# Start-up reorder: S5 parameter loads moved to the scalar queue, first-norm squares moved earlier, rotation and softplus set-up moved into the first mixer

A Trainium2 kernel in raw Bass, reviewed for correctness before it was run.

## The reference

~~~python
import math
import jax
import jax.numpy as jnp
from jax import lax
import numpy as np
D_MODEL = 1024
BATCH = 1
SEQ = 512
DEPTH = 2
N_META = 16
S5_WIDTH = 512
S5_GROUP = 16
S5_GROUPS = S5_WIDTH // S5_GROUP
S5_STATE = 64
DT_MIN = 1e-3
DT_MAX = 1e-1
LRU_WIDTH = 512
LRU_HEADS = 8
LRU_HEAD_DIM = LRU_WIDTH // LRU_HEADS
CONV_WIDTH = 4
LRU_C = 8.0
N_BRANCH = 2
D_IN = S5_WIDTH + 2 * LRU_WIDTH + N_BRANCH * D_MODEL
DENSE_FF = 3 * D_MODEL
N_EXPERTS = 8
TOP_K = 2
EXPERT_FF = 3 * D_MODEL // 2
MOE_BLOCK = 256
N_DENSE = (DEPTH + 1) // 2
N_MOE = DEPTH // 2
EPS = 1e-6
kernel_name = "hybrid_s5_rglru_gated_moe_trunk"
def rmsnorm(x, g):
    x32 = x.astype(jnp.float32)
    y = x32 * lax.rsqrt(jnp.mean(x32 * x32, axis=-1, keepdims=True) + EPS)
    return (y * g.astype(jnp.float32)).astype(x.dtype)
def _complex_linear_combine(left, right):
    a1r, a1i, b1r, b1i = left
    a2r, a2i, b2r, b2i = right
    return (a2r * a1r - a2i * a1i,
            a2r * a1i + a2i * a1r,
            a2r * b1r - a2i * b1i + b2r,
            a2r * b1i + a2i * b1r + b2i)
def _real_linear_combine(left, right):
    a1, b1 = left
    a2, b2 = right
    return (a1 * a2, a2 * b1 + b2)
def s5_branch(u, lam_re, lam_im, log_dt, b_re, b_im, c_re, c_im, d_skip, w_glu, b_glu):
    f32 = jnp.float32
    bsz, t, _ = u.shape
    u32 = u.astype(f32)
    ug = u32.reshape(bsz, t, S5_GROUPS, S5_GROUP)
    lr = lam_re.astype(f32)
    li = lam_im.astype(f32)
    dt = jnp.exp(log_dt.astype(f32))[:, None]
    mag = jnp.exp(lr * dt)
    ab_re = mag * jnp.cos(li * dt)
    ab_im = mag * jnp.sin(li * dt)
    den = lr * lr + li * li
    num_re = ab_re - 1.0
    coef_re = (num_re * lr + ab_im * li) / den
    coef_im = (ab_im * lr - num_re * li) / den
    br = b_re.astype(f32)
    bi = b_im.astype(f32)
    bb_re = coef_re[..., None] * br - coef_im[..., None] * bi
    bb_im = coef_re[..., None] * bi + coef_im[..., None] * br
    bu_re = jnp.einsum('btgh,gph->btgp', ug, bb_re)
    bu_im = jnp.einsum('btgh,gph->btgp', ug, bb_im)
    a_re = jnp.broadcast_to(ab_re, bu_re.shape)
    a_im = jnp.broadcast_to(ab_im, bu_re.shape)
    _, _, s_re, s_im = lax.associative_scan(
        _complex_linear_combine, (a_re, a_im, bu_re, bu_im), axis=1)
    y = (jnp.einsum('btgp,ghp->btgh', s_re, c_re.astype(f32))
         - jnp.einsum('btgp,ghp->btgh', s_im, c_im.astype(f32)))
    y = y.reshape(bsz, t, S5_WIDTH) + d_skip.astype(f32) * u32
    y = jax.nn.gelu(y).astype(u.dtype)
    return y * jax.nn.sigmoid(y @ w_glu + b_glu)
def rglru_branch(xb, gate_in, conv_w, conv_b, w_r, b_r, w_i, b_i, lam):
    f32 = jnp.float32
    bsz, t, c = xb.shape
    xc = lax.conv_general_dilated(
        xb, conv_w[:, None, :], window_strides=(1,), padding=[(CONV_WIDTH - 1, 0)],
        dimension_numbers=('NWC', 'WIO', 'NWC'), feature_group_count=c) + conv_b
    x32 = xc.astype(f32)
    xh = x32.reshape(bsz, t, LRU_HEADS, LRU_HEAD_DIM)
    r = jax.nn.sigmoid(jnp.einsum('btnh,nhk->btnk', xh, w_r.astype(f32)).reshape(bsz, t, c)
                       + b_r.astype(f32))
    i = jax.nn.sigmoid(jnp.einsum('btnh,nhk->btnk', xh, w_i.astype(f32)).reshape(bsz, t, c)
                       + b_i.astype(f32))
    log_a = -LRU_C * r * jax.nn.softplus(-lam.astype(f32))
    a = jnp.exp(log_a)
    mult = jnp.sqrt(-jnp.expm1(2.0 * log_a))
    b = mult * (i * x32)
    _, h = lax.associative_scan(_real_linear_combine, (a, b), axis=1)
    return (h * jax.nn.gelu(gate_in.astype(f32))).astype(xb.dtype)
def swiglu(h, w_gate, w_up, w_down):
    return (jax.nn.silu(h @ w_gate) * (h @ w_up)) @ w_down
def moe_swiglu(x2d, router_w, router_b, w_gate, w_up, w_down):
    n, d = x2d.shape
    logits = (x2d @ router_w).astype(jnp.float32) + router_b.astype(jnp.float32)
    top_val, top_idx = lax.top_k(logits, TOP_K)
    gates = jax.nn.softmax(top_val, axis=-1)
    nk = n * TOP_K
    flat_e = top_idx.reshape(nk)
    flat_tok = jnp.arange(nk, dtype=jnp.int32) // TOP_K
    flat_g = gates.reshape(nk)
    order = jnp.argsort(flat_e, stable=True)
    sorted_e = flat_e[order]
    counts = jnp.bincount(flat_e, length=N_EXPERTS)
    padded = ((counts + MOE_BLOCK - 1) // MOE_BLOCK) * MOE_BLOCK
    cum_pad = jnp.cumsum(padded)
    pad_start = cum_pad - padded
    start = jnp.cumsum(counts) - counts
    rank = jnp.arange(nk, dtype=jnp.int32) - start[sorted_e]
    dest = pad_start[sorted_e] + rank
    n_blocks = -(-nk // MOE_BLOCK) + N_EXPERTS
    n_slots = n_blocks * MOE_BLOCK
    slot_tok = jnp.full((n_slots,), n, dtype=jnp.int32).at[dest].set(flat_tok[order])
    slot_gate = jnp.zeros((n_slots,), jnp.float32).at[dest].set(flat_g[order])
    block_start = jnp.arange(n_blocks, dtype=jnp.int32) * MOE_BLOCK
    block_expert = jnp.minimum(jnp.searchsorted(cum_pad, block_start, side='right'),
                               N_EXPERTS - 1).astype(jnp.int32)
    x_pad = jnp.concatenate([x2d, jnp.zeros((1, d), x2d.dtype)], axis=0)
    xs = x_pad[slot_tok].reshape(n_blocks, MOE_BLOCK, d)
    def expert_block(args):
        xb, e = args
        return swiglu(xb, w_gate[e], w_up[e], w_down[e])
    ys = lax.map(expert_block, (xs, block_expert)).reshape(n_slots, d)
    ys = ys * slot_gate[:, None].astype(ys.dtype)
    out = jnp.zeros((n + 1, d), ys.dtype).at[slot_tok].add(ys)
    return out[:n]
def setup_inputs(seed: int = 0) -> dict:
    key = jax.random.key(seed)
    ks = iter(jax.random.split(key, 48))
    f32 = jnp.float32
    def nrm(shape, scale):
        return jax.random.normal(next(ks), shape, f32) * scale
    x = nrm((BATCH, SEQ, D_MODEL), 1.0)
    meta_tokens = nrm((N_META, D_MODEL), 1.0)
    mix_norm = 1.0 + nrm((DEPTH, D_MODEL), 0.01)
    w_in = nrm((DEPTH, D_MODEL, D_IN), D_MODEL ** -0.5)
    merge_bias = nrm((DEPTH, N_BRANCH * D_MODEL), 0.01)
    n_idx = jnp.arange(S5_STATE, dtype=f32)
    s5_lambda_re = -0.5 + nrm((DEPTH, S5_GROUPS, S5_STATE), 0.01)
    s5_lambda_im = math.pi * n_idx + nrm((DEPTH, S5_GROUPS, S5_STATE), 0.01)
    s5_log_dt = jax.random.uniform(next(ks), (DEPTH, S5_GROUPS), f32,
                                   math.log(DT_MIN), math.log(DT_MAX))
    s5_b_re = nrm((DEPTH, S5_GROUPS, S5_STATE, S5_GROUP), (2 * S5_GROUP) ** -0.5)
    s5_b_im = nrm((DEPTH, S5_GROUPS, S5_STATE, S5_GROUP), (2 * S5_GROUP) ** -0.5)
    s5_c_re = nrm((DEPTH, S5_GROUPS, S5_GROUP, S5_STATE), (2 * S5_STATE) ** -0.5)
    s5_c_im = nrm((DEPTH, S5_GROUPS, S5_GROUP, S5_STATE), (2 * S5_STATE) ** -0.5)
    s5_d = nrm((DEPTH, S5_WIDTH), 1.0)
    s5_w_glu = nrm((DEPTH, S5_WIDTH, S5_WIDTH), S5_WIDTH ** -0.5)
    s5_b_glu = nrm((DEPTH, S5_WIDTH), 0.01)
    s5_w_proj = nrm((DEPTH, S5_WIDTH, D_MODEL), S5_WIDTH ** -0.5)
    lru_conv_w = nrm((DEPTH, CONV_WIDTH, LRU_WIDTH), CONV_WIDTH ** -0.5)
    lru_conv_b = nrm((DEPTH, LRU_WIDTH), 0.01)
    lru_w_rgate = nrm((DEPTH, LRU_HEADS, LRU_HEAD_DIM, LRU_HEAD_DIM), LRU_HEAD_DIM ** -0.5)
    lru_b_rgate = nrm((DEPTH, LRU_WIDTH), 0.01)
    lru_w_igate = nrm((DEPTH, LRU_HEADS, LRU_HEAD_DIM, LRU_HEAD_DIM), LRU_HEAD_DIM ** -0.5)
    lru_b_igate = nrm((DEPTH, LRU_WIDTH), 0.01)
    a_c = jax.random.uniform(next(ks), (DEPTH, LRU_WIDTH), f32, 0.9, 0.999)
    s = a_c ** (1.0 / LRU_C)
    lru_lambda = jnp.log(s) - jnp.log1p(-s)
    lru_w_proj = nrm((DEPTH, LRU_WIDTH, D_MODEL), LRU_WIDTH ** -0.5)
    w_out = nrm((DEPTH, D_MODEL, D_MODEL), D_MODEL ** -0.5)
    ffn_norm = 1.0 + nrm((DEPTH, D_MODEL), 0.01)
    dense_w_gate = nrm((N_DENSE, D_MODEL, DENSE_FF), D_MODEL ** -0.5)
    dense_w_up = nrm((N_DENSE, D_MODEL, DENSE_FF), D_MODEL ** -0.5)
    dense_w_down = nrm((N_DENSE, DENSE_FF, D_MODEL), DENSE_FF ** -0.5)
    router_w = nrm((N_MOE, D_MODEL, N_EXPERTS), D_MODEL ** -0.5)
    router_b = nrm((N_MOE, N_EXPERTS), 0.01)
    moe_w_gate = nrm((N_MOE, N_EXPERTS, D_MODEL, EXPERT_FF), D_MODEL ** -0.5)
    moe_w_up = nrm((N_MOE, N_EXPERTS, D_MODEL, EXPERT_FF), D_MODEL ** -0.5)
    moe_w_down = nrm((N_MOE, N_EXPERTS, EXPERT_FF, D_MODEL), EXPERT_FF ** -0.5)
    final_norm = 1.0 + nrm((D_MODEL,), 0.01)
    return {
        "x": x, "meta_tokens": meta_tokens, "mix_norm": mix_norm, "w_in": w_in,
        "merge_bias": merge_bias, "s5_lambda_re": s5_lambda_re, "s5_lambda_im": s5_lambda_im,
        "s5_log_dt": s5_log_dt, "s5_b_re": s5_b_re, "s5_b_im": s5_b_im,
        "s5_c_re": s5_c_re, "s5_c_im": s5_c_im, "s5_d": s5_d, "s5_w_glu": s5_w_glu,
        "s5_b_glu": s5_b_glu, "s5_w_proj": s5_w_proj, "lru_conv_w": lru_conv_w,
        "lru_conv_b": lru_conv_b, "lru_w_rgate": lru_w_rgate, "lru_b_rgate": lru_b_rgate,
        "lru_w_igate": lru_w_igate, "lru_b_igate": lru_b_igate, "lru_lambda": lru_lambda,
        "lru_w_proj": lru_w_proj, "w_out": w_out, "ffn_norm": ffn_norm,
        "dense_w_gate": dense_w_gate, "dense_w_up": dense_w_up, "dense_w_down": dense_w_down,
        "router_w": router_w, "router_b": router_b, "moe_w_gate": moe_w_gate,
        "moe_w_up": moe_w_up, "moe_w_down": moe_w_down, "final_norm": final_norm,
    }
def reference(x, meta_tokens, mix_norm, w_in, merge_bias, s5_lambda_re, s5_lambda_im,
              s5_log_dt, s5_b_re, s5_b_im, s5_c_re, s5_c_im, s5_d, s5_w_glu, s5_b_glu,
              s5_w_proj, lru_conv_w, lru_conv_b, lru_w_rgate, lru_b_rgate, lru_w_igate,
              lru_b_igate, lru_lambda, lru_w_proj, w_out, ffn_norm, dense_w_gate,
              dense_w_up, dense_w_down, router_w, router_b, moe_w_gate, moe_w_up,
              moe_w_down, final_norm):
    bsz = x.shape[0]
    meta = jnp.broadcast_to(meta_tokens[None].astype(x.dtype), (bsz, N_META, D_MODEL))
    hs = jnp.concatenate([meta, x], axis=1)
    t = hs.shape[1]
    o_x = S5_WIDTH
    o_g = S5_WIDTH + LRU_WIDTH
    o_m = S5_WIDTH + 2 * LRU_WIDTH
    for layer in range(DEPTH):
        hn = rmsnorm(hs, mix_norm[layer])
        z = hn @ w_in[layer]
        u_s5 = z[..., :o_x]
        x_lru = z[..., o_x:o_g]
        g_lru = z[..., o_g:o_m]
        gates = jax.nn.sigmoid(z[..., o_m:] + merge_bias[layer]).reshape(
            bsz, t, N_BRANCH, D_MODEL)
        y_a = s5_branch(u_s5, s5_lambda_re[layer], s5_lambda_im[layer], s5_log_dt[layer],
                        s5_b_re[layer], s5_b_im[layer], s5_c_re[layer], s5_c_im[layer],
                        s5_d[layer], s5_w_glu[layer], s5_b_glu[layer]) @ s5_w_proj[layer]
        y_b = rglru_branch(x_lru, g_lru, lru_conv_w[layer], lru_conv_b[layer],
                           lru_w_rgate[layer], lru_b_rgate[layer], lru_w_igate[layer],
                           lru_b_igate[layer], lru_lambda[layer]) @ lru_w_proj[layer]
        y = gates[:, :, 0, :] * y_a + gates[:, :, 1, :] * y_b
        hs = hs + y @ w_out[layer]
        hn = rmsnorm(hs, ffn_norm[layer])
        j = layer // 2
        if layer % 2 == 0:
            hs = hs + swiglu(hn, dense_w_gate[j], dense_w_up[j], dense_w_down[j])
        else:
            f = moe_swiglu(hn.reshape(bsz * t, D_MODEL), router_w[j], router_b[j],
                           moe_w_gate[j], moe_w_up[j], moe_w_down[j])
            hs = hs + f.reshape(bsz, t, D_MODEL)
    return rmsnorm(hs[:, N_META:], final_norm)
_drawn_inputs = setup_inputs
def setup_inputs(seed=0):
    import zlib
    import numpy as np
    out = dict(_drawn_inputs(seed))
    spreads = {}
    factors = {'mix_norm': 4.663,
     'merge_bias': 8.0,
     's5_lambda_re': 64.0,
     's5_b_re': 3.217,
     's5_b_im': 2.943,
     's5_c_re': 2.945,
     's5_b_glu': 64.0,
     'lru_b_rgate': 25.92,
     'lru_b_igate': 8.0,
     'router_b': 25.608,
     'final_norm': 32.335,
     's5_c_im': 3.688,
     'lru_conv_b': 3.188,
     'ffn_norm': 8.0}
    for name, (base, spread) in spreads.items():
        noise = np.random.default_rng([zlib.crc32(name.encode()), seed]).standard_normal(out[name].shape)
        drawn = base * np.exp(spread * noise) if base else spread * noise
        out[name] = jnp.asarray(drawn.astype(out[name].dtype))
    for name, factor in factors.items():
        out[name] = (out[name] * factor).astype(out[name].dtype)
    return out
~~~

## The kernel before

This version passed the check below.

Parts that the change does not touch are left out, as marked.

~~~python
from contextlib import ExitStack
import concourse.bass as bass
from concourse import mybir
F32 = mybir.dt.float32
F32R = mybir.dt.float32r
ALU = mybir.AluOpType
ACT = mybir.ActivationFunctionType
AX_X = mybir.AxisListType.X
P = 128
D = 1024
DK = D // P
META = 16
T = 512 + META
TH = T // 2
LAYERS = 2
W5 = 512
MT = W5 // P
GROUPS, GC, GS = 32, 16, 64
L = P // GC
NC = T // L
GB = 4
NB = GROUPS // GB
PADW = (2 * L - 1) * GC
TAPS = 400
SP2 = LAYERS * GROUPS
FF = 1536
FT = FF // P
EXPERTS = 8
TOK = 88
TB = T // TOK
S = 216
SH = S // 2
WIDTHS = (128, 160, 192, S)
QMAX = -(-T // S) - 1
EXTRA = 2 * T // S
SLOTS = (EXPERTS + EXTRA) * S
ZROWS = 8
U32 = mybir.dt.uint32
EPS = 1e-6
LRU_C = 8.0
UNIT = 8 * P
RING = 3
U_IN = 28
U_GLU = 2
U_MIX = U_IN + U_GLU + 8 + 8
U_FF = 3 * FT
STEP = 6
BODY = 6
SLOT3 = 3
UNITS = LAYERS * U_MIX + (2 + EXPERTS) * U_FF
ACC_MIX, ACC_FF = 28, 16
# ... lines 52 to 56 left out
NCOL = _at
def build(nc, xT, W, cols_d, s5p, s5m, wg, rw, rb, fg, out, hs_d, u_d, y_d, xg_d, yg_d):
    ctx = ExitStack()
    with ctx:
# ... lines 61 to 79 left out
        def sem(name):
            return ctx.enter_context(nc.semaphore(name))
        H = shared(4 * 2 * DK * T)
# ... lines 83 to 92 left out
        FFR = shared(4 * 2 * FT * T)
# ... lines 94 to 129 left out
        LR = shared(4 * (14 * T + T + 3 + 8))
# ... lines 131 to 147 left out
        UU = shared(4 * GROUPS * NC)
# ... lines 149 to 154 left out
        api = place("api", [P, L + 1, SP2])
        sqr = place("sqr", [P, 7, SP2])
        sqi = place("sqi", [P, 7, SP2])
        mag8 = place("mag8", [P, SP2])
        cfr = place("cfr", [P, SP2])
        cfi = place("cfi", [P, SP2])
        sp8 = place("sp8", [P, LAYERS * MT])
        sp8n = place("sp8n", [P, LAYERS * MT])
        spt = [place(f"spt{i}", [P, LAYERS * MT]) for i in range(4)]
        sgn = place("sgn", [P, 2])
# ... lines 165 to 218 left out
        ot = place("ot", [TOK, 2, D], at=f)
        sqt = place("sqt", [TOK, D], at=f)
        assert cursor[0] <= nc.sbuf_usable_end
        acc = ctx.enter_context(nc.psum_tensor("acc", [P, 2, 2, 512], F32))
        side = ctx.enter_context(nc.psum_tensor("side", [P, 4, 512], F32))
        raw_landed = [sem(f"raw_landed{i}") for i in range(RING)]
        hi_ready = [sem(f"hi_ready{i}") for i in range(RING)]
        lo_ready = [sem(f"lo_ready{i}") for i in range(RING)]
        unit_done = [sem(f"unit_done{i}") for i in range(RING)]
        acc_free = [sem(f"acc_free{i}") for i in range(2)]
        x_landed, small_landed = sem("x_landed"), sem("small_landed")
        const_ready = sem("const_ready")
        hs_ready, sq_ready, ss_ready, rms_ready = sem("hs_ready"), sem("sq_ready"), sem("ss_ready"), sem("rms_ready")
        hn_ready, xh_ready, xl_ready = sem("hn_ready"), sem("xh_ready"), sem("xl_ready")
        hs_saved, hs_back = sem("hs_saved"), sem("hs_back")
        prep_act, prep_dve, prep_pool = sem("prep_act"), sem("prep_dve"), sem("prep_pool")
        up_ready, u_out, u_in = sem("up_ready"), sem("u_out"), sem("u_in")
        xp_ready, xc_ready, gg_ready = sem("xp_ready"), sem("xc_ready"), sem("gg_ready")
        gm_done, ri_ready = sem("gm_done"), sem("ri_ready")
        lru_a, lru_t, lru_m, lru_r = sem("lru_a"), sem("lru_t"), sem("lru_m"), sem("lru_r")
        yb_ready, ybh_ready, ybl_ready = sem("yb_ready"), sem("ybh_ready"), sem("ybl_ready")
        gates_ready = sem("gates_ready")
        pb_landed = [sem("pb_landed0"), sem("pb_landed1")]
        wg_landed = sem("wg_landed")
        m1t_ready, tab_ready, c_ready = sem("m1t_ready"), sem("tab_ready"), sem("c_ready")
        taps_done, taps_ready, turn_ready = sem("taps_done"), sem("taps_ready"), sem("turn_ready")
        p1_done, p2_done, p3_done = sem("p1_done"), sem("p2_done"), sem("p3_done")
        m_act, m_dve, m2_ready, rot_ready = sem("m_act"), sem("m_dve"), sem("m2_ready"), sem("rot_ready")
        ys_ready, y_out, y_in = sem("ys_ready"), [sem("y_out0"), sem("y_out1")], sem("y_in")
        y1_ready, y1h_ready, y1l_ready = sem("y1_ready"), sem("y1h_ready"), sem("y1l_ready")
        sg_ready, y2_ready, y2h_ready, y2l_ready = sem("sg_ready"), sem("y2_ready"), sem("y2h_ready"), sem("y2l_ready")
# ... lines 250 to 265 left out
        ZDMAS = -(-SLOTS // P) - (-EXTRA * S // P)
# ... lines 267 to 284 left out
        def slot_of(k):
            return divmod(k - 4, 3) if k >= 4 else (None, None)
        KIND = [("u", m) for m in range(MT)]
        for m in range(MT):
# ... lines 289 to 316 left out
            for t in range(TB):
                sp.wait_ge(ot_ready, t + 1)
                sp.dma_start(out[t * TOK:(t + 1) * TOK, :], ot[:, t % 2, :]).then_inc(out_done[t % 2], 16)
            for i in range(2):
                sp.wait_ge(out_done[i], 16 * TB // 2)
        @block.gpsimd
        def _(pool):
            g = nc.gpsimd
            chain = [0]
            def link(ins):
                chain[0] += 1
                ins.then_inc(pool_chain, 1)
                pool.wait_ge(pool_chain, chain[0])
            def tt(out, a, b, op):
                link(g.tensor_tensor(out, a, b, op))
            for n, i in (("lr", 0), ("li", 1), ("ldt", 2)):
                pool.dma_start(pp[n][:, :], s5p[:, i, :]).then_inc(prep_pool, 16)
            g.memset(ones[:, :], 1.0).then_inc(const_ready, 1)
            link(g.memset(ident[:, :], 0.0))
            g.affine_select(out=ident[:, 0:P], in_=ident[:, 0:P], compare_op=ALU.not_equal, fill=1.0, base=0,
                            pattern=[[-1, P]], channel_multiplier=1).then_inc(const_ready, 1)
            pool.wait_ge(const_ready, 2)
            link(g.memset(apr[:, 0, :], 1.0))
            link(g.memset(api[:, 0, :], 0.0))
            g.memset(xpad[:, 0:3], 0.0).then_inc(const_ready, 1)
            pool.dma_start(rws[:, :, :], rw).then_inc(prep_pool, 16)
            pool.dma_start(rbs[:, :], rb).then_inc(prep_pool, 16)
            pool.wait_ge(prep_act, 4)
            t1, t2 = pp["t1"][:, :], pp["t2"][:, :]
            c, s = pp["cos"][:, :], pp["sin"][:, :]
            tt(apr[:, 1, :], pp["mag"][:, :], c, ALU.mult)
            tt(api[:, 1, :], pp["mag"][:, :], s, ALU.mult)
            def product(outr, outi, ar, ai, br, bi, x1=t1, x2=t2):
                tt(x1, ar, br, ALU.mult)
                tt(x2, ai, bi, ALU.mult)
                tt(x1, x1, x2, ALU.subtract)
                tt(x2, ar, bi, ALU.mult)
                tt(outi, ai, br, ALU.mult)
                tt(outi, outi, x2, ALU.add)
                link(g.tensor_copy(outr, x1))
            pool.wait_ge(prep_dve, 2)
            link(g.tensor_scalar(pp["num"][:, :], apr[:, 1, :], 1.0, 0.0, ALU.subtract, ALU.add))
            num, lr, li = pp["num"][:, :], pp["lr"][:, :], pp["li"][:, :]
            tt(t1, num, lr, ALU.mult)
            tt(t2, api[:, 1, :], li, ALU.mult)
            tt(t1, t1, t2, ALU.add)
            tt(cfr[:, :], t1, pp["rden"][:, :], ALU.mult)
            tt(t1, api[:, 1, :], lr, ALU.mult)
            tt(t2, num, li, ALU.mult)
            tt(t1, t1, t2, ALU.subtract)
            tt(cfi[:, :], t1, pp["rden"][:, :], ALU.mult)
            for k in range(2, L + 1):
                product(apr[:, k, :], api[:, k, :], apr[:, k - 1, :], api[:, k - 1, :], apr[:, 1, :], api[:, 1, :])
            for l in range(LAYERS):
# ... lines 371 to 388 left out
                for b in range(NB):
# ... lines 390 to 407 left out
                    tt(x2, cb(cfi), b1, ALU.mult)
                    tt(by[:, :, :], x1, x2, ALU.subtract)
                    pool.wait_ge(c_ready, done + 1)
                    if b + 2 < NB:
# ... lines 412 to 423 left out
                    else:
                        pool.wait_ge(turn_ready, 1)
                    pool.wait_ge(m1t_ready, done + 1)
                    col1 = lambda x: x[:, gs].unsqueeze(2).to_broadcast([P, GB, NC - 1])
# ... lines 428 to 431 left out
                    for i in range(1, 7):
# ... lines 433 to 441 left out
                        tt(z4, sinT[:, :, 0:n], br, ALU.mult)
                        g.tensor_tensor(cosT[:, :, k:k + n], z1, z3, ALU.subtract)
                        last = g.tensor_tensor(sinT[:, :, k:k + n], z2, z4, ALU.add)
                        if i < 6:
# ... lines 446 to 466 left out
            def lower_hidden(b):
                with pool.Fori(0, FT // BODY) as it:
                    for i in range(BODY):
                        m = it * BODY + i
                        pool.wait_ge(fgh_ready, b * FT + m + 1)
                        g.tensor_tensor(fg2[:, m, 1, :], fx[:, i % SLOT3, :], fg2[:, m, 0, :].bitcast(F32), ALU.subtract)\
                            .then_inc(fgl_ready, 1)
            pool.dma_start(xt[:, :, :], xg_d[0:S, :].rearrange("(h p) c -> p h c", h=2)).then_inc(xt_landed, 16)
# ... lines 475 to 496 left out
        def _(act):
# ... lines 498 to 506 left out
                s, n = use(u, more)
                act.wait_ge(raw_landed[s], n * 16 + 16)
                if u >= RING:
                    act.wait_ge(unit_done[s], n)
                a.activation(wh[s][:, :], raw[s][:, :], ACT.Copy).then_inc(hi_ready[s], 1)
            def arrived(u, more=0):
                s, n = use(u, more)
                act.wait_ge(unit_done[s], n + 1)
            def square(i, m):
                if i == 0:
                    act.wait_ge(x_landed, 16 * DK)
                else:
                    act.wait_ge(hs_ready, hs_at_norm[i] - DK + m + 1)
                a.activation(hn[:, m, :], hs[:, m, :], ACT.Square).then_inc(sq_ready, 1)
            def norm(i):
                for m in range(DK if i == 0 else 0):
                    square(i, m)
                a.activation(warm[:, :], ones[:, 0:1], ACT.Sqrt)
                act.wait_ge(ss_ready, i + 1)
                a.activation(halves(rs[:, :]), side[:, 0:2, 0:TH], ACT.Sqrt, scale=1.0 / D, bias=EPS)\
                    .then_inc(rms_ready, 1)
                if i == 3:
                    return
                for m in range(DK):
                    act.wait_ge(hn_ready, i * DK + m + 1)
                    a.activation(xh[:, m, :], hn[:, m, :], ACT.Copy).then_inc(xh_ready, 1)
            def lru_pair(l, q):
                n = l * 2 + q
                act.wait_ge(ri_ready, 4 * n + 4)
                act.wait_ge(prep_dve, 4)
                if n:
                    act.wait_ge(yb_ready, 2 * n)
                for i in range(2):
                    t = l * MT + 2 * q + i
                    a.activation(th[:, i, :], ra[:, i, :], ACT.Tanh, scale=sp8[:, t:t + 1]).then_inc(lru_t, 1)
                act.wait_ge(lru_t, 2 * n + 2)
                for i in range(2):
                    t = l * MT + 2 * q + i
                    a.activation(ra[:, i, :], ra[:, i, :], ACT.Exp, scale=sp8n[:, t:t + 1]).then_inc(lru_a, 1)
                act.wait_ge(lru_m, n + 1)
                a.activation(th[:, :, :], th[:, :, :], ACT.Sqrt).then_inc(lru_r, 1)
# ... lines 548 to 551 left out
            def gate_sigmoid(l, q):
# ... lines 553 to 558 left out
                a.activation(halves(dst[:, t % 2, :]), side[:, 2:4, 0:TH], ACT.Sigmoid,
                             bias=col(("b_r", "b_i")[r], l, t)).then_inc(ri_ready, 1)
            def mixer(l):
                u0, a0 = mix_u[l], mix_acc[l]
                for k in range(U_IN):
# ... lines 564 to 581 left out
                    elif kind == "g":
                        a.activation(halves(gg[:, m, :]), src, ACT.Gelu_apprx_tanh).then_inc(acc_free[k % 2], 1)
                    else:
                        if m == 0:
                            act.wait_ge(xl_ready, xl_at_norm(2 * l) + DK)
# ... lines 587 to 657 left out
                for m in range(DK):
                    act.dma_start(hs[:, m, :], (hs_d if l else xT)[:, m, :]).then_inc(hs_back, 16)
                for m in range(DK):
                    split_hi(u0 + U_MIX - DK + m + 2)
                    if m:
                        square(2 * l + 1, m - 1)
                square(2 * l + 1, DK - 1)
            def expert(l, u0, e, e_all):
                with act.Fori(0, 2 * FT // STEP) as it:
# ... lines 667 to 672 left out
                        a.activation(halves(gt[:, 0, :]), acc[:, 0, :, 0:TH], ACT.Silu).then_inc(acc_free[0], 1)
                        split_hi(u + 3, more)
                        act.wait_ge(f_ready, e_all * FT + m + 1)
                        a.activation(fh[:, m, :], ft[:, 0, :], ACT.Copy).then_inc(fh_ready, 1)
            def down(u0, e, last):
                more = e * (U_FF // RING)
                for j in range(FT):
                    split_hi(u0 + 2 * FT + j + 2, more)
                    if last and j and (j - 1) % 3:
                        square(2, down_tile(j - 1))
                if last:
                    act.dma_start(hs_d[:, 0:DK - 1, :], hs[:, 0:DK - 1, :]).then_inc(hs_saved, 16)
                    square(2, DK - 1)
            def silu_table():
                a.activation(warm[:, :], ones[:, 0:1], ACT.Silu)
            act.wait_ge(prep_pool, 16 * 5)
            link(a.activation(pp["dt"][:, :], pp["ldt"][:, :], ACT.Exp))
            a.activation(pp["t1"][:, :], pp["dt"][:, :], ACT.Copy).then_inc(prep_act, 1)
            act.wait_ge(prep_dve, 1)
            link(a.activation(pp["mag"][:, :], pp["num"][:, :], ACT.Exp))
            a.activation(mag8[:, :], pp["num"][:, :], ACT.Exp, scale=float(L)).then_inc(prep_act, 1)
            a.activation(pp["sin"][:, :], pp["red"][:, :], ACT.Sin).then_inc(prep_act, 1)
            a.activation(pp["cos"][:, :], pp["red2"][:, :], ACT.Sin).then_inc(prep_act, 1)
            act.wait_ge(prep_dve, 3)
            a.activation(spt[1][:, :], spt[0][:, :], ACT.Exp, scale=-1.0).then_inc(prep_act, 1)
            split_hi(0)
            split_hi(1)
            norm(0)
            mixer(0)
            norm(1)
            for l in range(LAYERS):
                if l:
                    act.dma_start(hs_d[:, DK - 1:DK, :], hs[:, DK - 1:DK, :]).then_inc(hs_saved, 16)
                    norm(2)
                    mixer(1)
                    split_hi(ff_u[1] + 2)
                    norm(3)
# ... lines 710 to 718 left out
            for t in range(TB):
# ... lines 720 to 723 left out
                a.activation(hn_tok[:, t, :].rearrange("p (b c) -> p b c", b=2),
                             side[0:TOK, t % 2 * 2:t % 2 * 2 + 2, :], ACT.Copy).then_inc(hn_tok_ready, 1)
            a.nop().then_inc(y_stored, 16)
            def gather_hi(b, c):
                act.wait_ge(xt_read, b + 1)
# ... lines 729 to 732 left out
            def moe_block(b, nxt, ahead):
# ... lines 734 to 749 left out
                for j in range(FT):
# ... lines 751 to 760 left out
                    if j in (7, FT - 1):
                        rows_back(b, 0 if j == 7 else 1)
            def rows_back(b, c):
                act.wait_ge(y_tr, 2 * b + c + 1)
# ... lines 765 to 795 left out
        def _(dve):
# ... lines 797 to 804 left out
            def split_lo(u, more=0):
# ... lines 806 to 808 left out
                dve.wait_ge(hi_ready[s], n + 1)
                tt(wl[s][:, :], raw[s][:, :], wh[s][:, :].bitcast(F32), ALU.subtract).then_inc(lo_ready[s], 1)
            def arrived(u, more=0):
                s, n = use(u, more)
                dve.wait_ge(unit_done[s], n + 1)
            def norm(i):
                name, layer = (("mix_norm", 0), ("ffn_norm", 0), ("mix_norm", 1), ("ffn_norm", 1))[i]
                dve.wait_ge(rms_ready, i + 1)
                link(v.reciprocal(rs[:, :], rs[:, :]))
                def lower(m):
                    dve.wait_ge(xh_ready, xh_at_norm(i) + m + 1)
                    tt(xl[:, m, :], hn[:, m, :], xh[:, m, :].bitcast(F32), ALU.subtract).then_inc(xl_ready, 1)
                for m in range(DK):
                    g = col(name, layer, m)
# ... lines 823 to 852 left out
            def lru_scan(l, q):
                n = l * 2 + q
                dve.wait_ge(lru_r, n + 1)
                pair = slice(2 * q, 2 * q + 2)
                link(tt(ii[:, :, :], ii[:, :, :], th[:, :, :], ALU.mult))
                v.tensor_tensor_scan(th[:, 0, :], ra[:, 0, :], ii[:, 0, :], 0.0, ALU.mult, ALU.add)
                link(v.tensor_tensor_scan(th[:, 1, :], ra[:, 1, :], ii[:, 1, :], 0.0, ALU.mult, ALU.add))
                k = 4 + 2 * (2 * q + 1) + 1
                dve.wait_ge(acc_free[1], mix_acc[l] + k // 2 + 1)
                for i in range(2):
                    tt(gg[:, 2 * q + i, :], gg[:, 2 * q + i, :], th[:, i, :], ALU.mult).then_inc(yb_ready, 1)
            def lru_out(l, q):
                for t in (2 * q, 2 * q + 1):
                    dve.wait_ge(ybh_ready, l * MT + t + 1)
                    tt(ybl[:, t, :], gg[:, t, :], ybh[:, t, :].bitcast(F32), ALU.subtract).then_inc(ybl_ready, 1)
            def mixer(l):
                u0, a0 = mix_u[l], mix_acc[l]
                v.memset(cr[:, :, 0:1], 0.0)
                link(v.memset(sr[:, :, 0:1], 0.0))
                for k in range(U_IN):
                    split_lo(u0 + k + 2)
                    b, part = slot_of(k)
                    if b is None:
                        continue
                    n = l * NB + b
                    if part == 0:
                        dve.wait_ge(p1_done, n + 1)
                        for i in range(GB):
                            at = COLS["s5_d"][0] + l * GROUPS + b * GB + i
                            last = v.scalar_tensor_tensor(out=m3[:, i, :], in0=ident[:, 0:P], scalar=cols[:, at:at + 1],
                                                          in1=side[:, 1, i * P:(i + 1) * P], op0=ALU.mult, op1=ALU.add)
                        last.then_inc(m_dve, 1)
                        dve.wait_ge(c_ready, n + 1)
                        if n:
                            dve.wait_ge(p3_done, n)
                        gs = slice(l * GROUPS + b * GB, l * GROUPS + (b + 1) * GB)
                        w4 = [P, GB, L, GC]
# ... lines 890 to 897 left out
                        link(tt(q4(m2y), ab(api), cb(c1), ALU.mult))
                        tt(q4(m2y), d4, q4(m2y), ALU.subtract).then_inc(m2_ready, 1)
                        if b in (2, 4):
                            lru_pair(l, b // 2 - 1)
# ... lines 902 to 918 left out
                for m in range(MT):
                    dve.wait_ge(y1h_ready, l * MT + m + 1)
                    tt(chunked(y1l[:, m, :]), perm(yt[:, m, :, :]), chunked(y1h[:, m, :].bitcast(F32)),
                       ALU.subtract).then_inc(y1l_ready, 1)
                a1 = a0 + U_IN // 2
                for g in range(U_GLU):
# ... lines 925 to 931 left out
                    for i in range(2):
                        m = 2 * g + i
                        dve.wait_ge(y2h_ready, l * MT + m + 1)
                        tt(y2l[:, m, :], ft[:, i, :], y2h[:, m, :].bitcast(F32), ALU.subtract).then_inc(y2l_ready, 1)
                for m in range(DK):
                    u = u0 + U_IN + U_GLU + m
                    split_lo(u + 2)
                    arrived(u)
                    if m == 0:
                        dve.wait_ge(acc_free[0], a0 + 14)
                        dve.wait_ge(acc_free[1], a0 + 14)
                        dve.wait_ge(y2l_ready, (l + 1) * MT)
                    else:
                        dve.wait_ge(xl_ready, xh_at_mix(l) + m)
                    tt(halves(ft[:, 0, :]), acc[:, 0, :, 0:TH], halves(gates[:, m, :]), ALU.mult).then_inc(acc_free[0], 1)
# ... lines 947 to 950 left out
                    dve.wait_ge(xh_ready, xh_at_mix(l) + m + 1)
                    tt(xl[:, m, :], ft[:, 0, :], xh[:, m, :].bitcast(F32), ALU.subtract).then_inc(xl_ready, 1)
                for m in range(DK):
                    u = u0 + U_MIX - DK + m
# ... lines 955 to 959 left out
                    dve.wait_ge(hs_ready, hs_at_norm[2 * l + 1] - DK + m + 1)
                    v.nop().then_inc(acc_free[m % 2], 1)
            def expert(l, u0, e, e_all):
                with dve.Fori(0, 2 * FT // STEP) as it:
                    more = e * (U_FF // RING) + it * (STEP // RING)
                    for i in range(STEP // 2):
# ... lines 966 to 973 left out
                        dve.wait_ge(acc_free[1], uses)
                        v.nop().then_inc(f_ready, 1)
                        dve.wait_ge(fh_ready, e_all * FT + m + 1)
                        tt(fl[:, m, :], ft[:, 0, :], fh[:, m, :].bitcast(F32), ALU.subtract).then_inc(fl_ready, 1)
                        dve.wait_ge(fl_ready, e_all * FT + m + 1)
            def down(l, u0, e, e_all, last):
                more = e * (U_FF // RING)
                for j in range(FT):
# ... lines 982 to 993 left out
                    dve.wait_ge(hs_ready, seen + m + 1)
                    v.nop().then_inc(acc_free[m % 2], 1)
            v.memset(sgn[0:GS, 0:1], -1.0)
            v.memset(sgn[GS:P, 0:1], 1.0)
            v.memset(sgn[0:GS, 1:2], 1.0)
            link(v.memset(sgn[GS:P, 1:2], -1.0))
            dve.wait_ge(small_landed, 16)
            dve.wait_ge(prep_act, 1)
            ang, kk, red, red2 = (pp[n][:, :] for n in ("ang", "k", "red", "red2"))
            ROUND = 12582912.0
            C1, C2, C3 = 6.28125, 0.0019350051879882812, 3.019916e-07
            link(tt(ang, pp["li"][:, :], pp["dt"][:, :], ALU.mult))
            link(v.tensor_scalar(kk, ang, 0.15915494309189535, ROUND, ALU.mult, ALU.add))
            link(v.tensor_scalar(kk, kk, ROUND, 0.0, ALU.subtract, ALU.add))
            for c in (C1, C2, C3):
                link(v.scalar_tensor_tensor(out=ang, in0=kk, scalar=-c, in1=ang, op0=ALU.mult, op1=ALU.add))
            link(v.tensor_scalar(red, ang, 3.1415925, -3.1415925, ALU.min, ALU.max))
            link(v.tensor_scalar(kk, ang, 1.5707963267948966, -6.283185307179586, ALU.is_gt, ALU.mult))
            link(v.scalar_tensor_tensor(out=red2, in0=ang, scalar=1.5707963267948966, in1=kk, op0=ALU.add, op1=ALU.add))
            link(v.tensor_scalar(red2, red2, 3.1415925, -3.1415925, ALU.min, ALU.max))
            tt(pp["num"][:, :], pp["lr"][:, :], pp["dt"][:, :], ALU.mult).then_inc(prep_dve, 1)
            link(tt(pp["den"][:, :], pp["lr"][:, :], pp["lr"][:, :], ALU.mult))
            link(tt(pp["t3"][:, :], pp["li"][:, :], pp["li"][:, :], ALU.mult))
            link(tt(pp["den"][:, :], pp["den"][:, :], pp["t3"][:, :], ALU.add))
            v.reciprocal(pp["rden"][:, :], pp["den"][:, :]).then_inc(prep_dve, 1)
            at, n = COLS["lam"]
            lam = cols[:, at:at + LAYERS * n]
            s0, s1, s2, s3 = (x[:, :] for x in spt)
            link(v.tensor_scalar(s2, lam, -1.0, 0.0, ALU.mult, ALU.add))
            tt(s0, lam, s2, ALU.max).then_inc(prep_dve, 1)
            link(v.tensor_scalar(s3, s2, 0.0, 0.0, ALU.max, ALU.add))
            dve.wait_ge(prep_act, 5)
            link(v.tensor_scalar(s0, s1, 2.0, 0.0, ALU.add, ALU.add))
            link(v.reciprocal(s0, s0))
            link(tt(s1, s1, s0, ALU.mult))
            link(tt(s0, s1, s1, ALU.mult))
            link(v.tensor_scalar(s2, s0, 2.0 / 17, 2.0 / 15, ALU.mult, ALU.add))
            for d in (13, 11, 9, 7, 5, 3, 1):
                link(tt(s2, s2, s0, ALU.mult))
                link(v.tensor_scalar(s2, s2, 1.0, 2.0 / d, ALU.mult, ALU.add))
            link(tt(s2, s2, s1, ALU.mult))
            link(tt(s2, s2, s3, ALU.add))
            link(v.tensor_scalar(sp8[:, :], s2, LRU_C, 0.0, ALU.mult, ALU.add))
            v.tensor_scalar(sp8n[:, :], s2, -LRU_C, 0.0, ALU.mult, ALU.add).then_inc(prep_dve, 1)
            split_lo(0)
            split_lo(1)
            def link_square(outr, outi, ar, ai):
                tt(t1, ar, ar, ALU.mult)
                tt(t2, ai, ai, ALU.mult)
                link(tt(t3, ar, ai, ALU.mult))
                tt(outr, t1, t2, ALU.subtract)
                link(tt(outi, t3, t3, ALU.add))
            t1, t2, t3 = pp["ang"][:, :], pp["k"][:, :], pp["t3"][:, :]
            ur, ui = pp["cos"][:, :], pp["sin"][:, :]
            dve.wait_ge(prep_act, 4)
            n = 1
            while n < L:
                link_square(sqr[:, 0, :], sqi[:, 0, :], ur, ui)
                ur, ui = sqr[:, 0, :], sqi[:, 0, :]
                n *= 2
            tt(t1, ur, ur, ALU.mult)
            link(tt(t2, ui, ui, ALU.mult))
            link(tt(t1, t1, t2, ALU.add))
            link(v.tensor_scalar(t1, t1, -0.5, 1.5, ALU.mult, ALU.add))
            tt(ur, ur, t1, ALU.mult)
            link(tt(ui, ui, t1, ALU.mult))
            for k in range(1, 7):
                link_square(sqr[:, k, :], sqi[:, k, :], sqr[:, k - 1, :], sqi[:, k - 1, :])
            v.nop().then_inc(turn_ready, 1)
            norm(0)
            mixer(0)
            norm(1)
            for l in range(LAYERS):
                if l:
                    norm(2)
                    mixer(1)
                    split_lo(ff_u[1] + 2)
                    norm(3)
                    k = slice(0, TOK)
                    dve.wait_ge(lg_done, 1)
                    dve.wait_ge(const_ready, 4)
                    w3, w4 = [TOK, TB, EXPERTS], [TOK, TB, EXPERTS, EXPERTS]
                    link(tt(lg[k, :, :], acc[k, 0, 0, 0:TB * EXPERTS].rearrange("p (t e) -> p t e", t=TB),
                            rbs[k, :].unsqueeze(1).to_broadcast(w3), ALU.add))
                    mine = lg[k, :, :].unsqueeze(3).to_broadcast(w4)
                    other = lg[k, :, :].unsqueeze(2).to_broadcast(w4)
# ... lines 1080 to 1090 left out
                    link(v.reduce_max(v2[k], gtmp[k], AX_X))
                    tt(v2[k], v2[k], v1[k], ALU.subtract).then_inc(d_ready, 1)
                    continue
                with dve.Fori(0, ff_n[l] - 1) as e:
# ... lines 1095 to 1111 left out
            def steps(out, tmp, x):
                link(v.tensor_scalar(out, x, float(S), 0.0, ALU.is_ge, ALU.add))
                for q in range(2, QMAX + 1):
                    link(v.tensor_scalar(tmp, x, float(q * S), 0.0, ALU.is_ge, ALU.add))
                    link(tt(out, out, tmp, ALU.add))
            link(v.tensor_scalar(xtmp[k], off[k, TB, :], 1.0, 0.0, ALU.subtract, ALU.add))
            steps(extra[k], ebase[k], xtmp[k])
            link(v.tensor_tensor_scan(incl[k], oneE[k], extra[k], 0.0, ALU.mult, ALU.add))
            link(tt(ebase[k], incl[k], extra[k], ALU.subtract))
            steps(qq[k], slot[k], pos[k])
            link(v.tensor_scalar(big[k], pos[k], float(S), 0.0, ALU.is_ge, ALU.add))
            link(tt(xtmp[k], ebase[k], ev[k], ALU.subtract))
            link(v.tensor_scalar(xtmp[k], xtmp[k], float(EXPERTS - 1), 0.0, ALU.add, ALU.add))
            link(tt(slot[k], qq[k], xtmp[k].unsqueeze(1).to_broadcast(w8), ALU.add))
            link(tt(slot[k], slot[k], big[k], ALU.mult))
            link(tt(slot[k], slot[k], ev[k].unsqueeze(1).to_broadcast(w8), ALU.add))
            link(tt(slot[k], slot[k], qq[k], ALU.subtract))
            link(v.scalar_tensor_tensor(out=slot[k].rearrange("p t e -> p (t e)"),
                                        in0=slot[k].rearrange("p t e -> p (t e)"), scalar=float(S),
# ... lines 1131 to 1158 left out
            def gather_lo(b, c):
                dve.wait_ge(xgh_ready, b * 4 + c + 1)
                tt(xg[:, 2 * c:2 * c + 2, 1, :], side[:, c, 0:2 * S].rearrange("p (m s) -> p m s", m=2),
                   xg[:, 2 * c:2 * c + 2, 0, :].bitcast(F32), ALU.subtract).then_inc(xgl_ready, 1)
            def add_halves(out, a, bank, b, n):
                dve.wait_ge(half_ready[a], b * ACC_FF + (n + 1))
# ... lines 1165 to 1221 left out
        def _(pe):
# ... lines 1223 to 1263 left out
            def gate_mm(l, q):
# ... lines 1265 to 1275 left out
                ins.then_inc(gm_done, 1)
            def mixer(l):
                u0, a0 = mix_u[l], mix_acc[l]
                free(0, a0)
                free(1, a0)
                first_units(u0, xl_at_norm(2 * l))
                for k in range(2, U_IN):
# ... lines 1283 to 1312 left out
                    elif part == 1:
# ... lines 1314 to 1322 left out
                        ins.then_inc(p2_done, 1)
                    else:
                        pe.wait_ge(rot_ready, n + 1)
                        pe.wait_ge(m2_ready, n + 1)
# ... lines 1327 to 1358 left out
            def expert(l, u0, e, e_all):
                if e == 0:
# ... lines 1361 to 1363 left out
                    for i in range(2, STEP):
                        free(i % 2, i // 2 + ff_acc[l])
                        unit(u0 + i, [(k, i % 2, xh[:, k, :], xl[:, k, :], k == 0, k == DK - 1) for k in range(DK)])
                with pe.Fori(1 if e == 0 else 0, 2 * FT // STEP) as it:
                    more = e * (U_FF // RING) + it * (STEP // RING)
                    for i in range(STEP):
                        free(i % 2, e * ACC_FF + it * (STEP // 2) + (i // 2 + ff_acc[l]))
                        unit(u0 + i, [(k, i % 2, xh[:, k, :], xl[:, k, :], k == 0, k == DK - 1) for k in range(DK)], more)
            def down(l, u0, e, e_all, last=False):
                more = e * (U_FF // RING)
                for q in range(FT // 3):
                    tiles = [(2 * q + i, k) for i in range(2) for k in range(FT)]
                    for j in range(3):
                        jobs = []
                        for p, (m, k) in enumerate(tiles[8 * j:8 * j + 8]):
                            jobs.append((p, m % 2, fh[:, k, :], fl[:, k, :], k == 0, k == FT - 1))
                        pe.wait_ge(fl_ready, e_all * FT + (8 if q == 0 and j == 0 else FT))
                        for m, k in tiles[8 * j:8 * j + 8]:
                            if k == 0:
                                free(m % 2, e * ACC_FF + (ff_acc[l] + FT + q))
                        unit(u0 + 2 * FT + 3 * q + j, jobs, more)
                        n = 3 * q + j - 2
                        if last and n >= 0 and n % 3:
                            add_squares(2, down_tile(n))
                if last:
                    add_squares(2, DK - 2)
                    add_squares(2, DK - 1)
            norm(0)
            mixer(0)
            norm(1)
            for l in range(LAYERS):
                if l:
                    norm(2)
                    mixer(1)
                    norm(3)
                    pe.wait_ge(hn_ready, 4 * DK)
                    pe.wait_ge(prep_pool, 16 * 5)
                    for t in range(TB):
                        for k in range(DK):
                            ins = mm(acc[0:TOK, 0, 0, t * EXPERTS:(t + 1) * EXPERTS], hn[:, k, t * TOK:(t + 1) * TOK],
                                     rws[:, k, :], start=k == 0, stop=k == DK - 1)
                    ins.then_inc(lg_done, 1)
                    for n in range(2 * TB):
                        src, t = (hn, hs)[n // TB], n % TB
                        if n >= 2:
                            pe.wait_ge(*((hn_tok_ready, n - 1) if n - 2 < TB else (hs_tok_ready, n - 1 - TB)))
                        if n == 2:
                            pe.wait_ge(mask_ready, 1)
                            sel = mask[0:TOK, :, :].rearrange("p t e -> p (t e)")
                            mm(acc[0:TOK, 1, 0, 0:TB * EXPERTS], tris[0:TOK, :], sel, start=True, stop=True)
                            mm(acc[0:TOK, 1, 1, 0:TB * EXPERTS], ones[0:TOK, 0:TOK], sel, start=True, stop=True)\
                                .then_inc(pos_done, 1)
# ... lines 1416 to 1440 left out
            def moe_block(b, nxt, n=S):
# ... lines 1442 to 1453 left out
                for q in range(FT // 3):
                    tiles = [(m, k) for m, k in moe_down_order() if m // 2 == q]
                    for j in range(3):
                        pe.wait_ge(fgl_ready, b * FT + (8 if q == 0 and j < 2 else FT))
                        here = tiles[8 * j:8 * j + 8]
                        for m, k in here:
# ... lines 1460 to 1466 left out
                        if 3 * q + j in (7, 10, FT - 1):
                            first, end = {7: (0, 4), 10: (4, 6), FT - 1: (6, 8)}[3 * q + j]
                            pe.wait_ge(xgl_ready, b * 4 + (8 if nxt else 4))
                            for i in range(2):
                                pe.wait_ge(acc_free[i], b * ACC_FF + (ff_acc[1] + FT + end // 2))
# ... lines 1472 to 1496 left out
LRU_WB = 64
# ... lines 1498 to 1513 left out
def layout(inputs):
# ... lines 1515 to 1520 left out
    W = np.empty((UNITS, P, UNIT), np.float32)
# ... lines 1522 to 1560 left out
    cols[:, c:c + LAYERS * n] = np.tile(a["s5_d"].reshape(SP2, GC).T, (L, 1))
    arrays["cols"] = cols
    lam = [np.tile(a[k].reshape(SP2, GS).T, (2, 1)) for k in ("s5_lambda_re", "s5_lambda_im")]
# ... lines 1564 to 1576 left out
def kernel(**inputs):
# ... lines 1578 to 1582 left out
    args = [nc.dram_tensor(k, v.shape, F32, kind="ExternalInput").ap() for k, v in arrays.items()]
    out = nc.dram_tensor("out_0", (T, D), F32, kind="ExternalOutput").ap()
    scratch = [nc.dram_tensor(n, s, F32).ap() for n, s in
# ... lines 1586 to 1591 left out
~~~

## The change

The change shortens the path to the first matmuls. The three S5 parameter loads leave the GpSimd queue for the scalar queue under their own semaphore `prep_in`. ScalarE computes the squares of the first norm while those loads are in flight. VectorE defers the turn-factor and softplus chains into the first two steps of `mixer(0)`, where their consumers are still some way off.

~~~diff
--- before.py
+++ after.py
@@ -230,8 +230,9 @@
         const_ready = sem("const_ready")
         hs_ready, sq_ready, ss_ready, rms_ready = sem("hs_ready"), sem("sq_ready"), sem("ss_ready"), sem("rms_ready")
         hn_ready, xh_ready, xl_ready = sem("hn_ready"), sem("xh_ready"), sem("xl_ready")
         hs_saved, hs_back = sem("hs_saved"), sem("hs_back")
+        prep_in = sem("prep_in")
         prep_act, prep_dve, prep_pool = sem("prep_act"), sem("prep_dve"), sem("prep_pool")
         up_ready, u_out, u_in = sem("up_ready"), sem("u_out"), sem("u_in")
         xp_ready, xc_ready, gg_ready = sem("xp_ready"), sem("xc_ready"), sem("gg_ready")
         gm_done, ri_ready = sem("gm_done"), sem("ri_ready")
@@ -328,10 +329,8 @@
                 ins.then_inc(pool_chain, 1)
                 pool.wait_ge(pool_chain, chain[0])
             def tt(out, a, b, op):
                 link(g.tensor_tensor(out, a, b, op))
-            for n, i in (("lr", 0), ("li", 1), ("ldt", 2)):
-                pool.dma_start(pp[n][:, :], s5p[:, i, :]).then_inc(prep_pool, 16)
             g.memset(ones[:, :], 1.0).then_inc(const_ready, 1)
             link(g.memset(ident[:, :], 0.0))
             g.affine_select(out=ident[:, 0:P], in_=ident[:, 0:P], compare_op=ALU.not_equal, fill=1.0, base=0,
                             pattern=[[-1, P]], channel_multiplier=1).then_inc(const_ready, 1)
@@ -518,10 +517,8 @@
                 else:
                     act.wait_ge(hs_ready, hs_at_norm[i] - DK + m + 1)
                 a.activation(hn[:, m, :], hs[:, m, :], ACT.Square).then_inc(sq_ready, 1)
             def norm(i):
-                for m in range(DK if i == 0 else 0):
-                    square(i, m)
                 a.activation(warm[:, :], ones[:, 0:1], ACT.Sqrt)
                 act.wait_ge(ss_ready, i + 1)
                 a.activation(halves(rs[:, :]), side[:, 0:2, 0:TH], ACT.Sqrt, scale=1.0 / D, bias=EPS)\
                     .then_inc(rms_ready, 1)
@@ -684,9 +681,13 @@
                     act.dma_start(hs_d[:, 0:DK - 1, :], hs[:, 0:DK - 1, :]).then_inc(hs_saved, 16)
                     square(2, DK - 1)
             def silu_table():
                 a.activation(warm[:, :], ones[:, 0:1], ACT.Silu)
-            act.wait_ge(prep_pool, 16 * 5)
+            for n, i in (("lr", 0), ("li", 1), ("ldt", 2)):
+                act.dma_start(pp[n][:, :], s5p[:, i, :]).then_inc(prep_in, 16)
+            for m in range(DK):
+                square(0, m)
+            act.wait_ge(prep_in, 16 * 3)
             link(a.activation(pp["dt"][:, :], pp["ldt"][:, :], ACT.Exp))
             a.activation(pp["t1"][:, :], pp["dt"][:, :], ACT.Copy).then_inc(prep_act, 1)
             act.wait_ge(prep_dve, 1)
             link(a.activation(pp["mag"][:, :], pp["num"][:, :], ACT.Exp))
@@ -864,14 +865,16 @@
             def lru_out(l, q):
                 for t in (2 * q, 2 * q + 1):
                     dve.wait_ge(ybh_ready, l * MT + t + 1)
                     tt(ybl[:, t, :], gg[:, t, :], ybh[:, t, :].bitcast(F32), ALU.subtract).then_inc(ybl_ready, 1)
-            def mixer(l):
+            def mixer(l, setup=()):
                 u0, a0 = mix_u[l], mix_acc[l]
                 v.memset(cr[:, :, 0:1], 0.0)
                 link(v.memset(sr[:, :, 0:1], 0.0))
                 for k in range(U_IN):
                     split_lo(u0 + k + 2)
+                    if k < len(setup):
+                        setup[k]()
                     b, part = slot_of(k)
                     if b is None:
                         continue
                     n = l * NB + b
@@ -1021,48 +1024,50 @@
             s0, s1, s2, s3 = (x[:, :] for x in spt)
             link(v.tensor_scalar(s2, lam, -1.0, 0.0, ALU.mult, ALU.add))
             tt(s0, lam, s2, ALU.max).then_inc(prep_dve, 1)
             link(v.tensor_scalar(s3, s2, 0.0, 0.0, ALU.max, ALU.add))
-            dve.wait_ge(prep_act, 5)
-            link(v.tensor_scalar(s0, s1, 2.0, 0.0, ALU.add, ALU.add))
-            link(v.reciprocal(s0, s0))
-            link(tt(s1, s1, s0, ALU.mult))
-            link(tt(s0, s1, s1, ALU.mult))
-            link(v.tensor_scalar(s2, s0, 2.0 / 17, 2.0 / 15, ALU.mult, ALU.add))
-            for d in (13, 11, 9, 7, 5, 3, 1):
-                link(tt(s2, s2, s0, ALU.mult))
-                link(v.tensor_scalar(s2, s2, 1.0, 2.0 / d, ALU.mult, ALU.add))
-            link(tt(s2, s2, s1, ALU.mult))
-            link(tt(s2, s2, s3, ALU.add))
-            link(v.tensor_scalar(sp8[:, :], s2, LRU_C, 0.0, ALU.mult, ALU.add))
-            v.tensor_scalar(sp8n[:, :], s2, -LRU_C, 0.0, ALU.mult, ALU.add).then_inc(prep_dve, 1)
             split_lo(0)
             split_lo(1)
-            def link_square(outr, outi, ar, ai):
-                tt(t1, ar, ar, ALU.mult)
-                tt(t2, ai, ai, ALU.mult)
-                link(tt(t3, ar, ai, ALU.mult))
-                tt(outr, t1, t2, ALU.subtract)
-                link(tt(outi, t3, t3, ALU.add))
-            t1, t2, t3 = pp["ang"][:, :], pp["k"][:, :], pp["t3"][:, :]
-            ur, ui = pp["cos"][:, :], pp["sin"][:, :]
-            dve.wait_ge(prep_act, 4)
-            n = 1
-            while n < L:
-                link_square(sqr[:, 0, :], sqi[:, 0, :], ur, ui)
-                ur, ui = sqr[:, 0, :], sqi[:, 0, :]
-                n *= 2
-            tt(t1, ur, ur, ALU.mult)
-            link(tt(t2, ui, ui, ALU.mult))
-            link(tt(t1, t1, t2, ALU.add))
-            link(v.tensor_scalar(t1, t1, -0.5, 1.5, ALU.mult, ALU.add))
-            tt(ur, ur, t1, ALU.mult)
-            link(tt(ui, ui, t1, ALU.mult))
-            for k in range(1, 7):
-                link_square(sqr[:, k, :], sqi[:, k, :], sqr[:, k - 1, :], sqi[:, k - 1, :])
-            v.nop().then_inc(turn_ready, 1)
+            def turns():
+                def link_square(outr, outi, ar, ai):
+                    tt(t1, ar, ar, ALU.mult)
+                    tt(t2, ai, ai, ALU.mult)
+                    link(tt(t3, ar, ai, ALU.mult))
+                    tt(outr, t1, t2, ALU.subtract)
+                    link(tt(outi, t3, t3, ALU.add))
+                t1, t2, t3 = pp["ang"][:, :], pp["k"][:, :], pp["t3"][:, :]
+                ur, ui = pp["cos"][:, :], pp["sin"][:, :]
+                dve.wait_ge(prep_act, 4)
+                n = 1
+                while n < L:
+                    link_square(sqr[:, 0, :], sqi[:, 0, :], ur, ui)
+                    ur, ui = sqr[:, 0, :], sqi[:, 0, :]
+                    n *= 2
+                tt(t1, ur, ur, ALU.mult)
+                link(tt(t2, ui, ui, ALU.mult))
+                link(tt(t1, t1, t2, ALU.add))
+                link(v.tensor_scalar(t1, t1, -0.5, 1.5, ALU.mult, ALU.add))
+                tt(ur, ur, t1, ALU.mult)
+                link(tt(ui, ui, t1, ALU.mult))
+                for k in range(1, 7):
+                    link_square(sqr[:, k, :], sqi[:, k, :], sqr[:, k - 1, :], sqi[:, k - 1, :])
+                v.nop().then_inc(turn_ready, 1)
+            def softplus():
+                dve.wait_ge(prep_act, 5)
+                link(v.tensor_scalar(s0, s1, 2.0, 0.0, ALU.add, ALU.add))
+                link(v.reciprocal(s0, s0))
+                link(tt(s1, s1, s0, ALU.mult))
+                link(tt(s0, s1, s1, ALU.mult))
+                link(v.tensor_scalar(s2, s0, 2.0 / 17, 2.0 / 15, ALU.mult, ALU.add))
+                for d in (13, 11, 9, 7, 5, 3, 1):
+                    link(tt(s2, s2, s0, ALU.mult))
+                    link(v.tensor_scalar(s2, s2, 1.0, 2.0 / d, ALU.mult, ALU.add))
+                link(tt(s2, s2, s1, ALU.mult))
+                link(tt(s2, s2, s3, ALU.add))
+                link(v.tensor_scalar(sp8[:, :], s2, LRU_C, 0.0, ALU.mult, ALU.add))
+                v.tensor_scalar(sp8n[:, :], s2, -LRU_C, 0.0, ALU.mult, ALU.add).then_inc(prep_dve, 1)
             norm(0)
-            mixer(0)
+            mixer(0, (turns, softplus))
             norm(1)
             for l in range(LAYERS):
                 if l:
                     norm(2)
@@ -1396,9 +1401,9 @@
                     norm(2)
                     mixer(1)
                     norm(3)
                     pe.wait_ge(hn_ready, 4 * DK)
-                    pe.wait_ge(prep_pool, 16 * 5)
+                    pe.wait_ge(prep_pool, 16 * 2)
                     for t in range(TB):
                         for k in range(DK):
                             ins = mm(acc[0:TOK, 0, 0, t * EXPERTS:(t + 1) * EXPERTS], hn[:, k, t * TOK:(t + 1) * TOK],
                                      rws[:, k, :], start=k == 0, stop=k == DK - 1)
~~~

## The check

The check is the build for the chip, then a run in the instruction-level simulator with its race detector on. The run must end, and the outputs must be finite and agree with the reference within bounds. The ways it can end:

A. it passes
B. a data race: two accesses to the same memory (SBUF, PSUM or DRAM) that nothing orders, a PSUM bank conflict among them
C. a semaphore race: a wait that different increments can meet, or an increment or clear that is not ordered with a wait and can change what the wait sees
D. deadlock or hang: instructions wait on each other for ever, whether the build finds the cycle, the simulator stops, or the run times out
E. NaN or inf turns up in an output or on the way
F. wrong values: finite, but they differ from the reference by more than the check allows
G. a read of memory that was never written or still holds another tile's data, or an access out of bounds
H. the build refuses the kernel: no space, an operand or instruction that the hardware rules do not allow, or a check of the builder such as low-precision accumulation
I. the chip stops the program with an error

## The review, before the run

**Parameter loads.** Three ACT DMAs each add 16 to `prep_in`, and ACT waits for 48, which is the full count. VectorE reads `pp["li"]`, `pp["lr"]` and `pp["dt"]` after `dve.wait_ge(prep_act, 1)`. GpSimd reads after `pool.wait_ge(prep_act, 4)`. Both waits follow ACT's wait on `prep_in`, so the loads are ordered for all three engines.

**`prep_pool`.** Only `rws` and `rbs` still increment it, for a total of 32. PE waits `16 * 2`. VectorE reads `rbs` after `lg_done`, which follows that wait. The counts are sound.

**What the removed wait also ordered.** The old `act.wait_ge(prep_pool, 16 * 5)` covered more than the parameters. Its last two DMAs were issued after `pool.wait_ge(const_ready, 2)`. At that point const_ready counts `g.memset(ones[:, :], 1.0)` and the `affine_select`. ACT therefore inherited the order "`ones` is written".

ACT's first use of `ones` is in `norm(0)`: `a.activation(warm[:, :], ones[:, 0:1], ACT.Sqrt)`. It stands before `act.wait_ge(ss_ready, i + 1)`, so PE's own dependence on `ones` arrives too late to help.

Apart from ACT's own chain, the waits now ahead of that read are these:
- `x_landed` comes from the input loads.
- `prep_in` comes from ACT's own DMAs.
- `prep_dve` 1 and 3 come from VectorE, which up to there has waited only on `small_landed`, `prep_act` and its own chain.
- `raw_landed` for units 0 and 1 comes from the weight loads. `unit_done` is skipped because `u < RING`.

No visible path leads back to GpSimd. The Trainium skill's "Trainium Architecture — The Big Picture" says engines run independent streams and synchronise only through semaphores. The memset will be long finished in time, so the value would be right and no NaN would appear. A race detector should still report a GpSimd write and an ACT read of `ones` that nothing orders. A `const_ready` wait in the omitted opening lines of the ACT block, or a GpSimd dependence in the omitted load code, would close this.

**Early squares.** `square(0, m)` waits `x_landed` at `16 * DK` and adds eight to `sq_ready`, as before. Earlier `hn` writes cannot newly collide with `pp`. GpSimd already used `pp` unordered with those writes in the version that passed.

**Deferred `turns`.** It runs at k = 0 after `split_lo(u0 + 2)`, which needs no `unit_done`. It waits `prep_act` 4, raised before ACT enters `norm(0)`. GpSimd's `turn_ready` wait depends on `norm(0)` finishing, and `norm(0)` needs only early constants from GpSimd, so there is no cycle.

Scratch `ang`, `k` and `t3` now live longer. PE's unit 3 needs `lo_ready` from `split_lo(u0 + 3)`, which VectorE issues after `turns`. Anything that reuses `pp` from step 3 on is therefore still ordered. `cos` and `sin` are only read by `turns`.

**Deferred `softplus`.** It waits `prep_act` 5, which follows ACT's read of `s0` and write of `s1`, so overwriting `s0` is safe. It raises `prep_dve` to 4 at k = 1. ACT's `lru_pair` waits for 4, several steps later. `split_lo(u0 + 3)` needs unit 0 done on PE, which does not need softplus.

**Python scope.** `t1`, `ur`, `ui` and `n` are local to `turns`, and `s0`..`s3` are closed over unchanged. `mixer(1)` passes no set-up. The arithmetic is the same as before, so numerics do not move.

The place that deserves the least trust is the `warm` activation in ACT's `norm(0)`, with its read of `ones`.

A 0.27, B 0.60, C 0.02, D 0.04, E 0.01, F 0.02, G 0.02, H 0.015, I 0.005.

Forecast: B.

## The result

The version failed with a data race.

~~~text
RaceCondition: Single-core race (core 0)
READ(ones_142) without proper synchronization with prior op WRITE(ones_142) which is Pool instruction #5, but this READ is only synchronized with Pool instructions through #4.
Prior Instruction I-346 :  PL Memset out=[dt.float32@ones_142_set:[[128, 128], [1, 128]]] mode=Const constant=1065353216  update:S[const_ready]++1
Current Instruction I-2624 : ACT Activation out=[dt.float32@warm_141_set:[[1, 128], [1, 1]]] in=[dt.float32@ones_142_set:[[128, 128], [1, 1]], 0, 1, 0] func=ActivationFunctionType.Sqrt 
~~~

## The repair

A later version passed the same check. Against the failing version:

~~~diff
--- before.py
+++ after.py
@@ -512,18 +512,19 @@
                 s, n = use(u, more)
                 act.wait_ge(unit_done[s], n + 1)
             def square(i, m):
                 if i == 0:
                     act.wait_ge(x_landed, 16 * DK)
                 else:
                     act.wait_ge(hs_ready, hs_at_norm[i] - DK + m + 1)
                 a.activation(hn[:, m, :], hs[:, m, :], ACT.Square).then_inc(sq_ready, 1)
             def norm(i):
+                act.wait_ge(const_ready, 1)
                 a.activation(warm[:, :], ones[:, 0:1], ACT.Sqrt)
                 act.wait_ge(ss_ready, i + 1)
                 a.activation(halves(rs[:, :]), side[:, 0:2, 0:TH], ACT.Sqrt, scale=1.0 / D, bias=EPS)\
                     .then_inc(rms_ready, 1)
                 if i == 3:
                     return
                 for m in range(DK):
                     act.wait_ge(hn_ready, i * DK + m + 1)
                     a.activation(xh[:, m, :], hn[:, m, :], ACT.Copy).then_inc(xh_ready, 1)
~~~

## Why

The fault is a lost ordering between GpSimd's `g.memset(ones[:, :], 1.0).then_inc(const_ready, 1)` and ScalarE's `a.activation(warm[:, :], ones[:, 0:1], ACT.Sqrt)` at the start of `norm`. The tool names exactly these two. The prior operation is a Pool Memset of `ones` that raises `const_ready`. The current operation is an ACT Activation with `Sqrt` that reads one column of `ones` into `warm`.

Before the change, ScalarE's set-up began with `act.wait_ge(prep_pool, 16 * 5)`. Five DMAs from the GpSimd queue fed that semaphore, so 80 needed all five. The last two, for `rws` and `rbs`, stand in GpSimd's program after `pool.wait_ge(const_ready, 2)`. That wait could pass only after the `ones` memset and the `affine_select` had raised `const_ready`. ScalarE thus inherited "`ones` is written" from a wait that was nominally about parameter loads.

The change breaks that chain. The three loads move to `act.dma_start(pp[n][:, :], s5p[:, i, :]).then_inc(prep_in, 16)`, and the wait becomes `act.wait_ge(prep_in, 16 * 3)`. ScalarE's own DMAs feed it, so it says nothing about GpSimd.

Apart from ScalarE's own chain, the waits that the printed lines leave on it before `norm(0)` are on `x_landed`, `prep_in`, `prep_dve`, and `raw_landed` through `split_hi(0)` and `split_hi(1)`. In the printed lines VectorE raises `prep_dve` to 3 after waiting only on `small_landed`, `prep_act` and its own chain. None of these leads back to the memset. `act.wait_ge(ss_ready, i + 1)` comes one line after the read, so whatever it carries arrives too late.

The message says the read is synchronised with Pool instructions only through #4, and the write is #5. What the first four are is not shown. It does not name the trip of `norm`, but `norm(0)` is the first call on ScalarE, and the printed code leaves that read unordered.

The repair is one line, `act.wait_ge(const_ready, 1)`, placed just before the read. The `ones` memset is the first increment of `const_ready` in GpSimd's program, so the wait gives a direct edge from writer to reader. It cures the race rather than hiding it. The line stands in `norm` and so executes in all four calls. In the printed lines `const_ready` only grows, so the later calls pass at once. The wait also covers any later ScalarE read of `ones`, such as the one in `silu_table`, by program order.

The other changed lines are not at fault: the earlier `square(0, m)` calls, `turns` and `softplus` inside `mixer(0)`, and PE's `pe.wait_ge(prep_pool, 16 * 2)`. All of them stand unaltered in the version that passed.

Keeping a ScalarE wait for `prep_pool` at 32 should also restore the old chain. That is not run, and it would make start-up wait for two loads that ScalarE does not need.

## On a chip

Harm is unlikely, though nothing orders the two accesses: the skill's "Trainium Architecture — The Big Picture" says engines run independent streams that only semaphores tie together. By the code, the memset stands near the head of GpSimd's program, and the value read goes only into `warm`, for which no printed line shows a reader. This rests on the code and that page; no chip run is shown.

## The review in hindsight

The review was right, and named both the lost edge and the reading instruction. The deciding step was to ask what the removed wait had carried besides the parameters: "ACT therefore inherited the order "`ones` is written"." It then listed the printed waits on loads and other engines left ahead of the `warm` activation, traced each to its source, and noted that `ss_ready` comes after the read. It also predicted that the value read would be right, which kept the forecast on the race rather than on wrong values.

One step was thinner than it looked. The claim that early `hn` writes "cannot newly collide with `pp`" rests on GpSimd having used `pp` unordered with those writes in the passing version. That does not reach `pp["ldt"]`, which GpSimd does not read in the printed lines and whose load now runs beside the squares. The repaired version keeps that order and passed.

## What to carry to other kernels

When a wait is removed or moved to another semaphore, list everything it ordered, including what the incrementing engine had finished before it issued the counted work. Then find the first use of each such buffer on the waiting engine, and on any engine that was ordered only through it, and look for another path back to its writer. Constants and table warm-up operands count too: here the race detector objected to an unordered read whose result no printed line uses. Give such a read a direct wait on its writer's semaphore, at a count that cannot be reached without that write, so that the order does not hang on unrelated loads.
